# A change to a kernel

A Trainium2 kernel in Tile. Each change is traced through the code before it is run; then its result is given, and at the end why.

## The inputs

From the reference program:

~~~python
D_MODEL = 2048
BATCH = 1
SEQ = 256
DEPTH = 1
HEAD_DIM = 128
N_HEADS = D_MODEL // HEAD_DIM
N_HEADS_FOX = N_HEADS // 2
N_HEADS_DIL = N_HEADS - N_HEADS_FOX
D_FOX = N_HEADS_FOX * HEAD_DIM
D_DIL = N_HEADS_DIL * HEAD_DIM
D_MIX = D_FOX + D_DIL
SPLIT_SIZES = (D_FOX, D_FOX, D_FOX, N_HEADS_FOX, D_DIL, D_DIL, D_DIL)
SPLIT_POINTS = tuple(int(s) for s in np.cumsum(SPLIT_SIZES)[:-1])
N_IN = int(sum(SPLIT_SIZES))
D_FF = 4 * D_MODEL
Q_BLOCK = 128
DIL_PATTERNS = ((128, 1), (512, 4), (2048, 16))
DIL_BLOCK = 128
REL_BUCKETS = 32
REL_MAX_DISTANCE = 2048
NORM_EPS = 1e-6
NEG_INF = -1e30
kernel_name = "hymba_fox_dilated_hybrid"
_drawn_inputs = setup_inputs
def setup_inputs(seed: int = 0) -> dict:
    key = jax.random.key(seed)
    ks = jax.random.split(key, 12)
    f32 = jnp.float32
    return {
        "x": jax.random.normal(ks[0], (BATCH, SEQ, D_MODEL), f32),
        "norm1_g": 1.0 + 0.02 * jax.random.normal(ks[1], (DEPTH, D_MODEL), f32),
        "w_in": jax.random.normal(ks[2], (DEPTH, D_MODEL, N_IN), f32) * D_MODEL ** -0.5,
        "forget_b": jax.random.uniform(ks[3], (DEPTH, N_HEADS_FOX), f32, 1.0, 4.0),
        "rel_bias": 0.5 * jax.random.normal(ks[4], (REL_BUCKETS, N_HEADS_DIL), f32),
        "outnorm_a_g": 1.0 + 0.02 * jax.random.normal(ks[5], (DEPTH, D_FOX), f32),
        "outnorm_b_g": 1.0 + 0.02 * jax.random.normal(ks[6], (DEPTH, D_DIL), f32),
        "w_out": jax.random.normal(ks[7], (DEPTH, D_MIX, D_MODEL), f32) * D_MIX ** -0.5,
        "norm2_g": 1.0 + 0.02 * jax.random.normal(ks[8], (DEPTH, D_MODEL), f32),
        "w_mlp_in": jax.random.normal(ks[9], (DEPTH, D_MODEL, D_FF), f32) * D_MODEL ** -0.5,
        "w_mlp_out": jax.random.normal(ks[10], (DEPTH, D_FF, D_MODEL), f32) * D_FF ** -0.5,
        "final_norm_g": 1.0 + 0.02 * jax.random.normal(ks[11], (D_MODEL,), f32),
    }
def setup_inputs(seed=0):
    import zlib
    import numpy as np
    out = dict(_drawn_inputs(seed))
    spreads = {}
    factors = {'outnorm_a_g': 5.104, 'outnorm_b_g': 5.101, 'norm2_g': 3.784, 'final_norm_g': 2.908}
    for name, (base, spread) in spreads.items():
        noise = np.random.default_rng([zlib.crc32(name.encode()), seed]).standard_normal(out[name].shape)
        drawn = base * np.exp(spread * noise) if base else spread * noise
        out[name] = __import__('jax').numpy.asarray(drawn.astype(out[name].dtype))
    for name, factor in factors.items():
        out[name] = (out[name] * factor).astype(out[name].dtype)
    return out
~~~

## The kernel

This version passes the check below.

~~~python
import math
from contextlib import ExitStack
import numpy as np
import concourse.bass as bass
import concourse.tile as tile
from concourse import mybir
from concourse._compat import with_exitstack
from concourse.masks import make_identity
F32 = mybir.dt.float32
F32R = mybir.dt.float32r
BF16 = mybir.dt.bfloat16
AF = mybir.ActivationFunctionType
ALU = mybir.AluOpType
PSUM = bass.MemoryType.PSUM
DRAM = bass.MemoryType.DRAM
P = 128
D_MODEL = 2048
SEQ = 256
TB = SEQ // P
HD = 128
NH = 8
D_GRP = NH * HD
D_FF = 4 * D_MODEL
KT = D_MODEL // P
CW = 512
EPS = 1e-6
NEG = -1e30
BIG = 3e38
N_BUCKETS = 32
REL_MAX = 2048
PATTERNS = ((128, 1), (512, 4), (2048, 16))
RW = 3 * P
QSCALE = HD ** -0.5
LEAD = 3
LINE, NEAR, FAR = 64, 8, 56
TURNED = "qku"
WARM, WARM2 = 8, 1
def _constants():
    i = np.arange(P)
    upto = (i[:, None] <= i[None, :]).astype(np.float32)
    after = (i[:, None] > i[None, :]).astype(np.float32)
    tri = np.where(i[None, :] <= i[:, None], 0.0, NEG).astype(np.float32)
    head = (i[:, None] % 32 == np.arange(NH)[None, :]).astype(np.float32)
    pack = np.concatenate([after, -upto, np.zeros((P, P), np.float32), tri, head], axis=1)
    dist = np.arange(RW) - 127
    d = np.maximum(dist, 0)
    exact = N_BUCKETS // 2
    df = np.maximum(d.astype(np.float32), np.float32(1.0))
    large = exact + (
        np.log(df / np.float32(exact)) / np.float32(math.log(REL_MAX / exact)) * np.float32(N_BUCKETS - exact)
    ).astype(np.int32)
    bucket = np.where(d < exact, d, np.minimum(large, N_BUCKETS - 1))
    count = np.zeros(RW, np.int64)
    for window, dil in PATTERNS:
        count += (dist >= 0) & (dist % dil == 0) & (dist <= window)
    pick = np.zeros((N_BUCKETS + 1, RW), np.float32)
    pick[bucket, np.arange(RW)] = 1.0
    pick[N_BUCKETS] = np.where(count > 0, np.log(np.maximum(count, 1)), NEG)
    return np.ascontiguousarray(pack), pick
@with_exitstack
def kernel_body(
    ctx: ExitStack,
    tc: tile.TileContext,
    x: bass.AP,
    norm1_g: bass.AP,
    w_in: bass.AP,
    forget_b: bass.AP,
    rel_bias: bass.AP,
    outnorm_a_g: bass.AP,
    outnorm_b_g: bass.AP,
    w_out: bass.AP,
    norm2_g: bass.AP,
    w_mlp_in: bass.AP,
    w_mlp_out: bass.AP,
    final_norm_g: bass.AP,
    pack: bass.AP,
    pick: bass.AP,
    out: bass.AP,
):
    nc = tc.nc
    x2d = x.rearrange("b (t p) d -> p (b t) d", p=P)
    o2d = out.rearrange("b (t p) d -> p (b t) d", p=P)
    w_in, w_out, w_up, w_down = w_in[0], w_out[0], w_mlp_in[0], w_mlp_out[0]
    lead_in = ctx.enter_context(tc.tile_pool(name="lead_in", bufs=1))
    one = ctx.enter_context(tc.tile_pool(name="one", bufs=1))
    two = ctx.enter_context(tc.tile_pool(name="two", bufs=2))
    wraw = ctx.enter_context(tc.tile_pool(name="wraw", bufs=4))
    wsplit = ctx.enter_context(tc.tile_pool(name="wsplit", bufs=LEAD + 1))
    wide = ctx.enter_context(tc.tile_pool(name="wide", bufs=1))
    few = ctx.enter_context(tc.tile_pool(name="few", bufs=1))
    psum = ctx.enter_context(tc.tile_pool(name="psum", bufs=2, space=PSUM))
    dram = ctx.enter_context(tc.tile_pool(name="dram", bufs=1, space=DRAM))
    ctx.enter_context(tc.manual_schedule())
    chunks = []
    HALF = D_GRP // 2
    q_a, k_a, v_a = 0, D_GRP, 2 * D_GRP
    q_b, k_b, v_b = (3 * D_GRP + NH + i * D_GRP for i in range(3))
    groups = [(v_a, q_a, k_a, 1, 0), (v_a, q_a, k_a, 0, 0), (v_b, q_b, k_b, 0, 1), (v_b, q_b, k_b, 1, 1)]
    for g, (vc, qc, kc, half, kind) in enumerate(groups):
        for what, c0 in (("q", qc), ("v", vc), ("k", kc)):
            cols = CW + NH if (g == 0 and what == "v") else CW
            chunks.append((what, g, w_in, 0, c0 + half * HALF, cols, KT))
    for kind in range(2):
        for c in range(D_MODEL // CW):
            chunks.append(("o", (kind, c), w_out, kind * D_GRP, c * CW, CW, D_GRP // P))
    ROUNDS = D_FF // D_MODEL
    for r in range(ROUNDS):
        for c in range(4):
            chunks.append(("u", (r, c), w_up, 0, r * D_MODEL + c * CW, CW, KT))
        for c in range(4):
            chunks.append(("d", (r, c), w_down, r * D_MODEL, c * CW, CW, KT))
    steps, last_slot = [], {}
    for ci, (what, key, w, r0, c0, cols, kts) in enumerate(chunks):
        for s in range(kts // 2):
            steps.append((ci, s))
        last_slot[what, key] = 2 * len(steps) - 1
    raws, splits, forget_w = {}, {}, {}
    def load(i):
        if i >= len(steps) or steps[i][1] % 2 or (steps[i][0], steps[i][1] // 2) in raws:
            return
        ci, s = steps[i]
        _, _, w, r0, c0, cols, _ = chunks[ci]
        t = wraw.tile([P, 4, CW + NH], F32, name="raw")
        src = w[r0 + s * 256:r0 + s * 256 + 512, c0:c0 + cols].rearrange("(k p) c -> p k c", p=P)
        raws[ci, s // 2] = t
        if i == 0:
            return t, src
        n = 2 if i == 2 else 4
        for k in range(0, 4, n):
            nc.sync.dma_start(t[:, k:k + n, :cols], src[:, k:k + n])
    def split(i, j0=0, n=2):
        if i >= len(steps):
            return
        if j0:
            return split_rows(i, j0, n)
        ci, s = steps[i]
        t = raws[ci, s // 2][:, 2 * (s % 2):2 * (s % 2) + 2, :]
        if ci == len(chunks) - 1 and s < 4:
            hi, lo = (a[:, 4 * s:4 * s + 4, :].rearrange("p (k j) s -> p k (j s)", k=2) for a in (aT_hi, aT_lo))
        else:
            b = FAR if chunks[ci][0] in TURNED else NEAR
            hi, lo = (
                wsplit.tile([P, 2 * CW + LINE], F32R, name=n)[:, b:b + 2 * CW].rearrange("p (j c) -> p j c", j=2)
                for n in ("whi", "wlo")
            )
        if chunks[ci][5] > CW:
            f = wsplit.tile([P, 2, 2 * NH], F32R, name="wf")
            fh, fl = f[:, :, :NH], f[:, :, NH:]
            nc.gpsimd.tensor_copy(fh, t[:, :, CW:])
            nc.gpsimd.tensor_tensor(fl, t[:, :, CW:], fh.bitcast(F32), op=ALU.subtract)
            forget_w[i] = f
        splits[i] = (hi, lo)
        split_rows(i, j0, n)
    def split_rows(i, j, n):
        ci, s = steps[i]
        hi, lo = (a[:, j:j + n, :] for a in splits[i])
        t = raws[ci, s // 2][:, 2 * (s % 2) + j:2 * (s % 2) + j + n, :CW]
        nc.scalar.activation(hi, t, AF.Copy)
        nc.vector.tensor_tensor(lo, t, hi.bitcast(F32), op=ALU.subtract)
    xs = one.tile([P, TB, D_MODEL], F32, name="xs")
    grow = one.tile([48, P], F32, name="grow")
    ident = one.tile([P, P], F32, name="ident")
    zeros = two.tile([P, CW], F32, name="nat")
    warm = zeros[:, :CW // 2].bitcast(BF16)
    half_t = few.tile([P, TB], F32, name="half_t")
    ones = few.tile([P, 1], F32, name="ones")
    nc.vector.memset(zeros[:, :CW // 2], 0.0)
    nc.vector.memset(half_t, -0.5)
    nc.vector.memset(ones, 1.0)
    make_identity(nc, ident)
    def load_x(c0, c1):
        nc.sync.dma_start(xs[:, :, c0 * P:c1 * P], x2d[:, :, c0 * P:c1 * P])
    raw0, src0 = load(0)
    nc.sync.dma_start(raw0[:, 0, :CW], src0[:, 0, :])
    load_x(0, 2)
    nc.sync.dma_start(grow[0:16], norm1_g[0].rearrange("(k p) -> k p", p=P))
    nc.sync.dma_start(raw0[:, 1, :CW], src0[:, 1, :])
    load_x(2, 4)
    nc.sync.dma_start(raw0[:, 2:4, :CW], src0[:, 2:4, :])
    for c in range(1, 4):
        load_x(4 * c, 4 * c + 4)
        load(2 * c)
    fb = few.tile([P, NH], F32, name="fb")
    relx = few.tile([N_BUCKETS + 1, NH], F32, name="relx")
    nc.vector.memset(relx, 1.0)
    pk = few.tile([P, 4 * P + NH], F32, name="pk")
    pick_sb = two.tile([P, RW], F32, name="pr")[:N_BUCKETS + 1]
    def small_loads():
        for g, r0, r1 in ((norm2_g, 16, 32), (outnorm_a_g, 32, 40), (outnorm_b_g, 40, 48)):
            nc.sync.dma_start(grow[r0:r1], g[0].rearrange("(k p) -> k p", p=P))
        nc.sync.dma_start(fb, bass.AP(tensor=forget_b.tensor, offset=forget_b.offset, ap=[[0, P], [1, NH]]))
        nc.sync.dma_start(relx[:N_BUCKETS], rel_bias)
        nc.sync.dma_start(pk, pack)
        nc.sync.dma_start(pick_sb, pick)
    mask = pk[:, 2 * P:4 * P]
    head = pk[:, 4 * P:]
    gcat = one.tile([P, TB, P], F32R, name="gcat")
    pw = psum.tile([P, 512], F32, name="sc")
    def idle_products(n):
        for _ in range(n):
            nc.tensor.matmul(pw, warm[:, :P], warm, start=True, stop=True)
    nc.scalar.activation(ones, ones, AF.Copy)
    gT = lead_in.tile([P, 96], F32, name="gT")[:, :48]
    def gains(k0, k1):
        p = psum.tile([P, 512], F32, name="tr")
        nc.tensor.transpose(p[:, :k1], grow[:k1], ident[:k1, :k1])
        nc.vector.tensor_copy(gT[:, k0:k1], p[:, k0:k1])
    wide.tile([P, NEAR], F32, name="ahead")
    aT_hi = wide.tile([P, KT, SEQ], F32R, name="aT_hi")
    aT_lo = wide.tile([P, KT, SEQ], F32R, name="aT_lo")
    def split_psum(hi, lo, src, scale=None):
        if scale is None:
            nc.scalar.activation(hi, src, AF.Copy)
            nc.vector.tensor_tensor(lo, src, hi.bitcast(F32), op=ALU.subtract)
        else:
            nc.scalar.activation(hi, src, AF.Copy, scale=scale)
            nc.vector.scalar_tensor_tensor(
                lo, src, scale, hi.bitcast(F32), op0=ALU.mult, op1=ALU.subtract
            )
    def to_features(kt0, gain, n=2):
        p = psum.tile([P, 512], F32, name="tr")
        for j in range(n):
            for t in range(TB):
                c = (kt0 + j) * P
                nc.tensor.transpose(p[:, j * SEQ + t * P:j * SEQ + (t + 1) * P], xs[:, t, c:c + P], ident)
        for j in range(n):
            kt = kt0 + j
            split_psum(aT_hi[:, kt, :], aT_lo[:, kt, :], p[:, j * SEQ:(j + 1) * SEQ], gT[:, gain + kt:gain + kt + 1])
    def rsqrt(dst, ssq, n):
        w = dst.shape[1]
        v = few.tile([P, TB], F32, name="rs_v", bufs=2)[:, :w]
        t = few.tile([P, TB], F32, name="rs_t", bufs=2)[:, :w]
        nc.vector.tensor_scalar(v, ssq, 1.0 / n, EPS, op0=ALU.mult, op1=ALU.add)
        nc.gpsimd.tensor_tensor(dst, v, half_t[:, :w], op=ALU.pow)
        nc.vector.tensor_tensor(t, dst, dst, op=ALU.mult)
        nc.vector.tensor_tensor(t, t, v, op=ALU.mult)
        nc.vector.tensor_scalar(t, t, -0.5, 1.5, op0=ALU.mult, op1=ALU.add)
        nc.vector.tensor_tensor(dst, dst, t, op=ALU.mult)
    ssq1 = few.tile([P, TB, 4], F32, name="ssq1")
    ssq1s = few.tile([P, TB], F32, name="ssq1s")
    rstd1 = few.tile([P, TB], F32, name="rstd1")
    def first_squares(t, c):
        unused = yT_hi[:, 2 * (4 * t + c):2 * (4 * t + c) + 2, :].rearrange("p k s -> p (k s)")
        xc = xs[:, t, c * CW:(c + 1) * CW]
        if t == 0:
            nc.scalar.activation(unused, xc, AF.Square, accum_out=ssq1[:, t, c:c + 1])
        else:
            nc.vector.tensor_tensor_reduce(unused, xc, xc, 1.0, 0.0, ALU.mult, ALU.add, ssq1[:, t, c:c + 1])
    def first_norm():
        nc.vector.tensor_reduce(ssq1s, ssq1, axis=mybir.AxisListType.X, op=ALU.add)
        rsqrt(rstd1, ssq1s, D_MODEL)
    accs = {}
    def operands(what, key):
        if what == "o":
            return yT_hi, yT_lo, key[0] * NH
        if what == "d":
            return hT_hi, hT_lo, 0
        return aT_hi, aT_lo, 0
    def product(acc, a, kt, t, w, j, cols, go, end):
        (ah, al, base), (hi, lo) = a, w
        xh, xl = (p[:, base + kt, t * P:(t + 1) * P] for p in (ah, al))
        nc.tensor.matmul(acc, xh, hi[:, j, cols], start=go, stop=False)
        nc.tensor.matmul(acc, xl, hi[:, j, cols], start=False, stop=False)
        nc.tensor.matmul(acc, xh, lo[:, j, cols], start=False, stop=end)
    def turned_product(ci, i, j, kt, kts):
        if kt == 0:
            accs[ci] = [psum.tile([P, CW], F32, name="acc", bufs=4) for _ in range(2)]
        hi, lo = splits[i]
        terms = ((hi, aT_hi), (hi, aT_lo), (lo, aT_hi))
        for b in range(4):
            acc = accs[ci][b // 2][:, b % 2 * SEQ:(b % 2 + 1) * SEQ]
            for n, (w, a) in enumerate(terms):
                nc.tensor.matmul(acc, w[:, j, b * P:(b + 1) * P], a[:, kt, :],
                                 start=kt == 0 and b % 2 == 0 and n == 0, stop=kt == kts - 1 and n == 2,
                                 skip_group_check=True)
    def products(i, j):
        ci, s = steps[i]
        what, key, _, _, _, cols, kts = chunks[ci]
        kt = 2 * s + j
        if what in TURNED:
            return turned_product(ci, i, j, kt, kts)
        if kt == 0:
            accs[ci] = [psum.tile([P, CW], F32, name="acc", bufs=4) for _ in range(TB)]
            if cols > CW:
                accs["f"] = psum.tile([P, 512], F32, name="sc")
        a = operands(what, key)
        go, end = kt == 0, kt == kts - 1
        for t in range(TB):
            product(accs[ci][t], a, kt, t, splits[i], j, slice(0, CW), go, end)
        if cols > CW:
            for n, part in enumerate(a[:2]):
                nc.tensor.matmul(accs["f"][:2 * NH, :SEQ], forget_w[i][:, j], part[:, kt, :],
                                 start=go and n == 0, stop=end and n == 1)
    side = {}
    def at(i, f, *a):
        side.setdefault(i, []).append((f, a))
    logf = few.tile([P, TB, NH], F32, name="logf")
    lf_hi, lf_lo = (
        two.tile([P, 3 * P], F32R, name=n)[:, :2 * P].rearrange("p (t q h) -> p t q h", t=TB, q=4)
        for n in ("p_hi", "p_lo")
    )
    nc.gpsimd.memset(lf_hi.bitcast(F32), 0.0)
    nc.gpsimd.memset(lf_lo.bitcast(F32), 0.0)
    fTs = []
    def drain_f():
        fTs.append(two.tile([P, CW], F32, name="nat")[:2 * NH, :SEQ])
        nc.vector.tensor_copy(fTs[0], accs.pop("f")[:2 * NH, :SEQ])
    def forget_gates():
        f = psum.tile([P, 512], F32, name="tr")
        for t in range(TB):
            nc.tensor.transpose(f[:, 2 * t * NH:2 * (t + 1) * NH], fTs[0][:, t * P:(t + 1) * P], ident[:2 * NH, :2 * NH])
        z = few.tile([P, TB, NH], F32, name="fz")
        e = few.tile([P, TB, NH], F32, name="fe")
        u = few.tile([P, TB, NH], F32, name="fu")
        d = few.tile([P, TB, NH], F32, name="fd")
        n = few.tile([P, TB, NH], F32, name="fn")
        for t in range(TB):
            for k, add in enumerate((fb, z[:, t, :])):
                nc.vector.scalar_tensor_tensor(
                    z[:, t, :], f[:, (2 * t + k) * NH:(2 * t + k + 1) * NH], rstd1[:, t:t + 1], add,
                    op0=ALU.mult, op1=ALU.add,
                )
        nc.scalar.activation(e, z, AF.Abs)
        nc.scalar.activation(e, e, AF.Exp, scale=-1.0)
        nc.vector.tensor_scalar(u, e, 1.0, None, op0=ALU.add)
        nc.vector.tensor_scalar(d, u, 1.0, None, op0=ALU.subtract)
        nc.vector.tensor_scalar(n, d, 0.0, None, op0=ALU.is_equal)
        nc.vector.tensor_tensor(d, d, n, op=ALU.add)
        nc.vector.reciprocal(d, d)
        nc.scalar.activation(u, u, AF.Ln)
        nc.vector.tensor_tensor(u, u, d, op=ALU.mult)
        nc.vector.tensor_tensor(u, u, n, op=ALU.add)
        nc.vector.tensor_tensor(u, u, e, op=ALU.mult)
        nc.vector.scalar_tensor_tensor(logf, z, 0.0, u, op0=ALU.min, op1=ALU.subtract)
        split_psum(lf_hi[..., :NH], lf_lo[..., :NH], logf[:, :, None, :].to_broadcast([P, TB, 4, NH]))
    gate_s = one.tile([P, SEQ], F32R, name="gate_s")
    gate_t = one.tile([P, SEQ], F32R, name="gate_t")
    def gate_sums():
        m = psum.tile([P, 512], F32, name="tr")
        for t in range(TB):
            for n, lf in enumerate((lf_hi, lf_lo)):
                nc.tensor.matmul(m[:, t * P:(t + 1) * P], lf[:, t].rearrange("p q h -> p (q h)"), gcat[:, t],
                                 start=n == 0, stop=n == 1)
        m = m[:, :SEQ]
        nc.scalar.activation(gate_t, m, AF.Copy)
        nc.vector.tensor_tensor(gate_s, m, gate_t.bitcast(F32), op=ALU.subtract)
        nc.scalar.activation(gate_t[32:64], gate_s[32:64].bitcast(F32), AF.Copy)
        nc.vector.tensor_scalar(gate_s[96:128], gate_s[96:128].bitcast(F32), -1.0, None, op0=ALU.mult)
        nc.vector.tensor_scalar(gate_s[64:96], gate_t[64:96].bitcast(F32), -1.0, None, op0=ALU.mult)
        nc.vector.memset(gate_s[:64].bitcast(F32), 1.0)
        nc.vector.memset(gate_t[64:128].bitcast(F32), 1.0)
    relT = one.tile([P, NH, SEQ], F32, name="relT")
    rel_d = dram.tile([NH, RW], F32, name="rel_d")
    def rel_row():
        p = psum.tile([P, 512], F32, name="sc")
        nc.tensor.matmul(p[:NH, :RW], relx, pick_sb, start=True, stop=True)
        row = two.tile([P, RW], F32, name="neg")[:NH]
        nc.vector.tensor_copy(row, p[:NH, :RW])
        nc.gpsimd.dma_start(rel_d, row)
    def rel_back():
        nc.gpsimd.dma_start(
            yT_lo[:, NH:, :].bitcast(F32), bass.AP(tensor=rel_d.tensor, offset=rel_d.offset, ap=[[1, P], [RW, NH], [1, SEQ]])
        )
    def rel_turn():
        back = yT_lo[:, NH:, :].bitcast(F32)
        nc.gpsimd.tensor_copy(relT, bass.AP(tensor=back.tensor, offset=back.offset + SEQ - 1,
                                            ap=[back.ap[0], back.ap[1], [-1, SEQ]]))
    qkv = {}
    yT_hi = wide.tile([P, 2 * NH, SEQ], F32R, name="big_hi")
    yT_lo = wide.tile([P, 2 * NH, SEQ], F32R, name="big_lo")
    def drain_v(g, ci):
        acc = accs.pop(ci)
        vh = one.tile([P, TB, CW], F32R, name="v_hi")
        vl = one.tile([P, TB, CW], F32R, name="v_lo")
        for t in range(TB):
            split_psum(vh[:, t, :], vl[:, t, :], acc[t], rstd1[:, t:t + 1])
        qkv[g, "v"] = (vh, vl)
    rows1 = one.tile([P, SEQ], F32, name="rows1")
    def first_norm_rows():
        d = two.tile([P, CW], F32, name="nat")
        square = d[:, SEQ:SEQ + P]
        nc.gpsimd.memset(square, 1.0)
        p = psum.tile([P, 512], F32, name="tr")
        for t in range(TB):
            nc.vector.tensor_scalar(d[:, t * P:(t + 1) * P], ident, rstd1[:, t:t + 1], None, op0=ALU.mult)
        nc.tensor.matmul(p[:, :SEQ], square, d[:, :SEQ], start=True, stop=True)
        nc.scalar.activation(rows1, p[:, :SEQ], AF.Copy)
    def drain_qk(g, what, ci, half):
        if half == 0:
            qkv[g, what] = [one.tile([P, 4, SEQ], F32R, name=what + n) for n in ("_hi", "_lo")]
        th, tl = qkv[g, what]
        acc = accs[ci][half]
        n = two.tile([P, CW], F32, name="nat")
        nc.vector.scalar_tensor_tensor(
            n.rearrange("p (h s) -> p h s", h=2), acc.rearrange("p (h s) -> p h s", h=2),
            QSCALE if what == "q" else 1.0, rows1[:, None, :].to_broadcast([P, 2, SEQ]),
            op0=ALU.mult, op1=ALU.mult,
        )
        split_psum(
            th[:, 2 * half:2 * half + 2, :].rearrange("p h s -> p (h s)"),
            tl[:, 2 * half:2 * half + 2, :].rearrange("p h s -> p (h s)"), n,
        )
    decay = {}
    def decay_of(hd):
        decay[hd] = two.tile([P, SEQ], F32R, name="gate_h", bufs=1)
        nc.gpsimd.tensor_scalar(
            decay[hd], gate_t.bitcast(F32), head[:, hd:hd + 1], 1.0, op0=ALU.mult, op1=ALU.mult
        )
    probs, turned = {}, {}
    def scores(g, h):
        half, kind = groups[g][3:]
        hd = half * 4 + h
        qh, ql = qkv[g, "q"]
        kh, kl = qkv[g, "k"]
        s = psum.tile([P, 512], F32, name="sc")
        terms = ((qh, kh), (qh, kl), (ql, kh))
        spans = ((0, 0, P), (1, P, 3 * P))
        for t, c0, c1 in spans:
            if kind == 0:
                nc.tensor.matmul(s[:, c0:c1], gate_s[:, t * P:(t + 1) * P], decay[hd][:, :c1 - c0],
                                 start=True, stop=False)
            for n, (q, k) in enumerate(terms):
                nc.tensor.matmul(
                    s[:, c0:c1], q[:, h, t * P:(t + 1) * P], k[:, h, :c1 - c0],
                    start=n == 0 and kind == 1, stop=n == 2,
                )
        decay.pop(hd, None)
        neg = two.tile([P, 3 * P], F32, name="neg")
        pr = two.tile([P, 3 * P], F32, name="pr")
        st = few.tile([P, 3, TB], F32, name="st", bufs=2)
        for t, c0, c1 in spans:
            add = (mask if kind == 0 else relT[:, hd])[:, SEQ - (c1 - c0):]
            nc.vector.tensor_tensor_reduce(
                neg[:, c0:c1], s[:, c0:c1], add, -1.0, BIG, ALU.add, ALU.min, st[:, 0, t:t + 1]
            )
        for t, c0, c1 in spans:
            nc.scalar.activation(
                pr[:, c0:c1], neg[:, c0:c1], AF.Exp, bias=st[:, 0, t:t + 1], scale=-1.0,
                accum_out=st[:, 1, t:t + 1],
            )
        nc.vector.reciprocal(st[:, 2, :], st[:, 1, :])
        for t, c0, c1 in spans:
            nc.vector.tensor_scalar(pr[:, c0:c1], pr[:, c0:c1], st[:, 2, t:t + 1], None, op0=ALU.mult)
        probs[g, h] = pr
    def turn_probs(g, h):
        pr = probs.pop((g, h))
        p = psum.tile([P, 512], F32, name="tr")
        for j in range(3):
            nc.tensor.transpose(p[:, j * P:(j + 1) * P], pr[:, j * P:(j + 1) * P], ident)
        ph = two.tile([P, 3 * P], F32R, name="p_hi")
        pl = two.tile([P, 3 * P], F32R, name="p_lo")
        split_psum(ph, pl, p[:, :3 * P])
        turned[g, h] = (ph, pl)
    sq = [one.tile([P, SEQ], F32, name=f"sq{k}") for k in range(2)]
    seen = [0, 0]
    def values(g, h):
        half, kind = groups[g][3:]
        hd = kind * NH + half * 4 + h
        vh, vl = qkv[g, "v"]
        ph, pl = turned.pop((g, h))
        y = psum.tile([P, 512], F32, name="sc")
        terms = ((vh, ph), (vh, pl), (vl, ph))
        for t, c0, c1, o0 in ((0, 0, SEQ, 0), (1, SEQ, 3 * P, P)):
            for n, (v, p) in enumerate(terms):
                nc.tensor.matmul(
                    y[:, o0:SEQ], v[:, t, h * P:(h + 1) * P], p[:, c0:c1],
                    start=t == 0 and n == 0, stop=t == 1 and n == 2,
                )
        first = seen[kind] == 0
        s = sq[kind] if first else two.tile([P, SEQ], F32, name="sqt", bufs=1)
        nc.scalar.activation(s, y[:, :SEQ], AF.Square)
        if not first:
            nc.gpsimd.tensor_tensor(sq[kind], sq[kind], s, op=ALU.add)
        split_psum(yT_hi[:, hd, :], yT_lo[:, hd, :], y[:, :SEQ], gT[:, 32 + hd:33 + hd])
        seen[kind] += 1
    rstdo = [few.tile([P, TB], F32, name=f"rstdo{k}") for k in range(2)]
    def group_norm(kind):
        p = psum.tile([P, 512], F32, name="tr")
        for t in range(TB):
            nc.tensor.matmul(p[:, t:t + 1], sq[kind][:, t * P:(t + 1) * P], ones, start=t == 0, stop=t == 1,
                             skip_group_check=True)
        rsqrt(rstdo[kind], p[:, :TB], D_GRP)
    ssq2 = few.tile([P, TB, 4], F32, name="ssq2")
    ssq2s = few.tile([P, TB], F32, name="ssq2s")
    rstd2 = few.tile([P, TB], F32, name="rstd2")
    rstd2sq = few.tile([P, TB], F32, name="rstd2sq")
    def drain_o(kind, c, ci):
        acc = accs.pop(ci)
        for t in range(TB):
            xc = xs[:, t, c * CW:(c + 1) * CW]
            nc.vector.scalar_tensor_tensor(xc, acc[t], rstdo[kind][:, t:t + 1], xc, op0=ALU.mult, op1=ALU.add)
            if kind == 1:
                unused = two.tile([P, CW], F32, name="nat")
                nc.scalar.activation(unused, xc, AF.Square, accum_out=ssq2[:, t, c:c + 1])
    def second_norm():
        nc.vector.tensor_reduce(ssq2s, ssq2, axis=mybir.AxisListType.X, op=ALU.add)
        rsqrt(rstd2, ssq2s, D_MODEL)
        nc.vector.tensor_tensor(rstd2sq, rstd2, rstd2, op=ALU.mult)
    hT_hi, hT_lo = yT_hi, yT_lo
    def drain_u(c, ci):
        acc = accs.pop(ci)
        for half in range(2):
            h = two.tile([P, CW], F32, name="nat")
            nc.scalar.activation(h, acc[half], AF.Relu)
            nc.vector.tensor_tensor(h, h, h, op=ALU.mult)
            k0 = 4 * c + 2 * half
            split_psum(
                hT_hi[:, k0:k0 + 2, :].rearrange("p k s -> p (k s)"),
                hT_lo[:, k0:k0 + 2, :].rearrange("p k s -> p (k s)"), h,
            )
    gf = relT.rearrange("p h s -> p (h s)")
    ssq3 = few.tile([P, TB, 5], F32, name="ssq3")
    ssq3s = few.tile([P, TB], F32, name="ssq3s")
    rstd3 = few.tile([P, TB], F32, name="rstd3")
    def load_gf():
        nc.sync.dma_start(
            gf, bass.AP(tensor=final_norm_g.tensor, offset=final_norm_g.offset, ap=[[0, P], [1, D_MODEL]])
        )
    def drain_d(r, c, ci):
        for t in range(TB):
            add_down(accs[ci][t], t, slice(c * CW, (c + 1) * CW), c if r == ROUNDS - 1 else None)
    def add_down(acc, t, cs, n):
        nc.vector.scalar_tensor_tensor(
            xs[:, t, cs], acc[:, :cs.stop - cs.start], rstd2sq[:, t:t + 1], xs[:, t, cs], op0=ALU.mult, op1=ALU.add
        )
        if n is not None:
            unused = two.tile([P, CW], F32, name="nat")
            unused, xc, total = unused[:, :cs.stop - cs.start], xs[:, t, cs], ssq3[:, t, n:n + 1]
            if cs.stop < D_MODEL:
                nc.scalar.activation(unused, xc, AF.Square, accum_out=total)
                put_gain(t, cs)
            else:
                nc.vector.tensor_tensor_reduce(unused, xc, xc, 1.0, 0.0, ALU.mult, ALU.add, total)
    def put_gain(t, cs):
        nc.vector.tensor_tensor(xs[:, t, cs], xs[:, t, cs], gf[:, cs], op=ALU.mult)
    def sum_before(t, n):
        s = ssq3s[:, t:t + 1]
        nc.vector.tensor_reduce(s, ssq3[:, t, :n], axis=mybir.AxisListType.X, op=ALU.add)
        nc.vector.tensor_scalar(s, s, D_MODEL * EPS, None, op0=ALU.add)
    def finish(t, n, cs):
        r, s = rstd3[:, t:t + 1], ssq3s[:, t:t + 1]
        v = few.tile([P, 1], F32, name="fi_v", bufs=2)
        u = few.tile([P, 1], F32, name="fi_u", bufs=2)
        ru = few.tile([P, 1], F32, name="fi_ru", bufs=2)
        nc.vector.tensor_scalar(v, ssq3[:, t, n:n + 1], s, 1.0 / D_MODEL, op0=ALU.add, op1=ALU.mult)
        nc.gpsimd.tensor_tensor(r, v, half_t[:, :1], op=ALU.pow)
        put_gain(t, cs)
        nc.vector.scalar_tensor_tensor(u, r, v, r, op0=ALU.mult, op1=ALU.mult)
        nc.vector.tensor_scalar(u, u, -0.5, 1.5, op0=ALU.mult, op1=ALU.add)
        nc.gpsimd.tensor_tensor(ru, r, u, op=ALU.mult)
        for c, (a, b) in enumerate(((0, 384), (384, 896), (896, 1408), (1408, 2048))):
            xc = xs[:, t, a:b]
            if c == 1:
                nc.scalar.activation(xc, xc, AF.Copy, scale=ru)
            else:
                nc.vector.tensor_scalar(xc, xc, r, u, op0=ALU.mult, op1=ALU.mult)
            nc.sync.dma_start(o2d[:, t, a:b], xc)
    def last_chunk(done):
        ci = len(chunks) - 1
        what, key, _, _, _, _, kts = chunks[ci]
        i0 = len(steps) - kts // 2
        c0 = D_MODEL - CW
        for t, a, b, n in ((0, 0, CW, 3), (1, 0, CW // 2, 3), (1, CW // 2, CW, 4)):
            acc = psum.tile([P, CW], F32, name="acc", bufs=4)
            for kt in range(kts):
                if t == 0 and kt % 2 == 0:
                    split(done + 1 + kt // 2)
                product(acc[:, :b - a], operands(what, key), kt, t, splits[i0 + kt // 2], kt % 2, slice(a, b),
                        kt == 0, kt == kts - 1)
                if t == 0:
                    run_side(2 * i0 + kt)
            if b == CW:
                sum_before(t, n)
            add_down(acc, t, slice(c0 + a, c0 + b), n)
            if b == CW:
                finish(t, n, slice(c0 + a, c0 + b))
    def run_side(n):
        for f, a in side.get(n, []):
            f(*a)
    for ci, (what, key, *_rest) in enumerate(chunks[:-1]):
        e = last_slot[what, key]
        if what == "v":
            at(e, drain_v, key, ci)
            if key == 0:
                at(e, drain_f)
                at(e + 2, forget_gates)
                at(e + 6, gate_sums)
                at(e + 4, rel_row)
                at(e + 5, rel_back)
                at(e + 55, rel_turn)
        elif what in "qk":
            late = 14 if what == "q" else 0
            at(e + late, drain_qk, key, what, ci, 0)
            at(e + late + 1, drain_qk, key, what, ci, 1)
            if what == "k":
                kind = groups[key][4]
                for h in range(4):
                    n = e + 6 + 4 * h
                    if kind == 0:
                        at(n - 3, decay_of, groups[key][3] * 4 + h)
                    at(n, scores, key, h)
                    at(n + 6, turn_probs, key, h)
                    at(n + 11, values, key, h)
                    if h == 3 and key % 2:
                        at(n + 13, group_norm, kind)
        elif what == "o":
            at(e, drain_o, *key, ci)
            if key[0] == 1:
                at(e + 2, to_features, 4 * key[1], 16)
                at(e + 3, to_features, 4 * key[1] + 2, 16)
                if key[1] == 3:
                    at(e + 4, second_norm)
        elif what == "u":
            at(e, drain_u, key[1], ci)
        else:
            at(e, drain_d, *key, ci)
            if key == (ROUNDS - 1, 0):
                at(e - 8, load_gf)
    idle_products(WARM)
    split(0, 0, 1)
    gains(0, 16)
    to_features(0, 0, 1)
    split(0, 1, 1)
    to_features(1, 0, 1)
    idle_products(WARM2)
    at(0, split, 1)
    at(0, to_features, 2, 0, 1)
    at(0, to_features, 3, 0, 1)
    for k in range(4, KT):
        at(k - 3, to_features, k, 0, 1)
    for i, n in enumerate((1, 3, 4, 6, 8, 10, 12, 13, 15)):
        at(n, split, i + 2)
    for c in range(4):
        for t in range(TB):
            at(3 * c + 4 + t, first_squares, t, c)
    at(9, small_loads)
    at(15, first_norm)
    at(19, first_norm_rows)
    at(20, gains, 16, 48)
    at(21, nc.vector.tensor_copy, gcat, pk[:, :2 * P].rearrange("p (t s) -> p t s", t=TB))
    ahead = 2 * LEAD + 1
    final = len(steps) - KT // 2
    upto = {final - 4: final, final - 3: final + 1, final - 2: final + 3, final - 1: final + 5}
    done = 10
    for i in range(final):
        if i:
            load(i + ahead)
        for k in range(done + 1, upto.get(i, i + LEAD) + 1):
            split(k)
            load(k + LEAD + 2)
            done = k
        for j in range(2):
            products(i, j)
            run_side(2 * i + j)
    last_chunk(done)
_INS = ['x', 'norm1_g', 'w_in', 'forget_b', 'rel_bias', 'outnorm_a_g', 'outnorm_b_g', 'w_out', 'norm2_g',
        'w_mlp_in', 'w_mlp_out', 'final_norm_g']
_OUTS = [((1, 256, 2048), 'float32')]
def kernel(**inputs):
    import numpy as _np
    import concourse.bacc as _bacc
    import concourse.tile as _tile
    from concourse import mybir as _mybir
    from concourse.bass_utils import run_bass_kernel_spmd as _run
    nc = _bacc.Bacc("TRN2", target_bir_lowering=False, num_devices=1)
    arrays, args = {}, []
    consts = dict(zip(("pack", "pick"), _constants()))
    for name in _INS + list(consts):
        a = _np.ascontiguousarray(consts[name] if name in consts else inputs[name])
        arrays[f"in_{name}_dram"] = a
        args.append(nc.dram_tensor(f"in_{name}_dram", a.shape, _mybir.dt.from_np(a.dtype), kind="ExternalInput").ap())
    for i, (shape, dtype) in enumerate(_OUTS):
        dt = _mybir.dt.from_np(_np.dtype(dtype))
        args.append(nc.dram_tensor(f"out_{i}_dram", shape, dt, kind="ExternalOutput").ap())
    with _tile.TileContext(nc) as tc:
        kernel_body(tc, *args)
    r = _run(nc, [arrays], core_ids=[0])
    got = tuple(r.results[0][f"out_{i}_dram"] for i in range(len(_OUTS)))
    return got[0]
~~~

## The check

Each version is built for the chip and then run in the instruction-level simulator with its race detector on. The run must end, and the outputs must be finite and agree with the reference within bounds. A version can fail by a data race, a semaphore race, a deadlock, NaN or inf, wrong values, a read of memory that it has not written, or a refusal by the build. The simulator fills memory that was never written with NaN and refuses most reads of bytes that still belong to an earlier tile. Tile gives a tile its slot at its first write; tiles of one tag take their slots in the order in which the code first writes them, while other ready work may be reordered; a deadlock over slots is found when the kernel is built. The race detector takes semaphore waits and drains, with what follows from them, as order. Queue order serves between TensorE's matmuls and transposes, except in the row-tile case below; on another engine it does not order a compute instruction's write after an earlier compute instruction's read, whatever the distance. It also counts as data races, when nothing orders them, two engines on one PSUM bank and 32-partition quadrant, reads included; two matmuls from different row tiles of one tiling mode into one bank and quadrant; and two Pool instructions in which different Q7 cores both read or both write the same 16 partitions, the cores being counted from each operand's start partition. A wait on an engine's compute instruction covers its earlier compute instructions. Most reads of SBUF or PSUM bytes last written under another tensor's name are refused, padding included.

## Change 1, to the kernel above

~~~diff
--- before.py
+++ after.py
@@ -41,7 +41,7 @@
     after = (i[:, None] > i[None, :]).astype(np.float32)
     tri = np.where(i[None, :] <= i[:, None], 0.0, NEG).astype(np.float32)
     head = (i[:, None] % 32 == np.arange(NH)[None, :]).astype(np.float32)
-    pack = np.concatenate([after, -upto, np.zeros((P, P), np.float32), tri, head], axis=1)
+    pack = np.concatenate([np.zeros((P, P), np.float32), tri, head, after, -upto], axis=1)
     dist = np.arange(RW) - 127
     d = np.maximum(dist, 0)
     exact = N_BUCKETS // 2
@@ -183,17 +183,19 @@
     fb = few.tile([P, NH], F32, name="fb")
     relx = few.tile([N_BUCKETS + 1, NH], F32, name="relx")
     nc.vector.memset(relx, 1.0)
-    pk = few.tile([P, 4 * P + NH], F32, name="pk")
+    pk = few.tile([P, 2 * P + NH], F32, name="pk")
+    sums = two.tile([P, CW], F32, name="nat")[:, :2 * P]
     pick_sb = two.tile([P, RW], F32, name="pr")[:N_BUCKETS + 1]
     def small_loads():
         for g, r0, r1 in ((norm2_g, 16, 32), (outnorm_a_g, 32, 40), (outnorm_b_g, 40, 48)):
             nc.sync.dma_start(grow[r0:r1], g[0].rearrange("(k p) -> k p", p=P))
         nc.sync.dma_start(fb, bass.AP(tensor=forget_b.tensor, offset=forget_b.offset, ap=[[0, P], [1, NH]]))
         nc.sync.dma_start(relx[:N_BUCKETS], rel_bias)
-        nc.sync.dma_start(pk, pack)
+        nc.sync.dma_start(pk, pack[:, :2 * P + NH])
+        nc.sync.dma_start(sums, pack[:, 2 * P + NH:])
         nc.sync.dma_start(pick_sb, pick)
-    mask = pk[:, 2 * P:4 * P]
-    head = pk[:, 4 * P:]
+    mask = pk[:, :2 * P]
+    head = pk[:, 2 * P:]
     gcat = one.tile([P, TB, P], F32R, name="gcat")
     pw = psum.tile([P, 512], F32, name="sc")
     def idle_products(n):
@@ -291,6 +293,9 @@
             for n, part in enumerate(a[:2]):
                 nc.tensor.matmul(accs["f"][:2 * NH, :SEQ], forget_w[i][:, j], part[:, kt, :],
                                  start=go and n == 0, stop=end and n == 1)
+    def settle():
+        p = psum.tile([P, 512], F32, name="tr")
+        nc.tensor.transpose(p[:, :P], ident, ident)
     side = {}
     def at(i, f, *a):
         side.setdefault(i, []).append((f, a))
@@ -402,7 +407,7 @@
         )
     decay = {}
     def decay_of(hd):
-        decay[hd] = two.tile([P, SEQ], F32R, name="gate_h", bufs=1)
+        decay[hd] = two.tile([P, SEQ], F32R, name="gate_h")
         nc.gpsimd.tensor_scalar(
             decay[hd], gate_t.bitcast(F32), head[:, hd:hd + 1], 1.0, op0=ALU.mult, op1=ALU.mult
         )
@@ -581,6 +586,7 @@
         e = last_slot[what, key]
         if what == "v":
             at(e, drain_v, key, ci)
+            at(e, settle)
             if key == 0:
                 at(e, drain_f)
                 at(e + 2, forget_gates)
@@ -589,20 +595,24 @@
                 at(e + 5, rel_back)
                 at(e + 55, rel_turn)
         elif what in "qk":
-            late = 14 if what == "q" else 0
-            at(e + late, drain_qk, key, what, ci, 0)
-            at(e + late + 1, drain_qk, key, what, ci, 1)
+            for half in range(2):
+                late = half if what == "k" else (2 if key else 5) + 5 * half
+                at(e + late, drain_qk, key, what, ci, half)
             if what == "k":
                 kind = groups[key][4]
                 for h in range(4):
-                    n = e + 6 + 4 * h
+                    n = e + 6 + 7 * (h // 2)
                     if kind == 0:
                         at(n - 3, decay_of, groups[key][3] * 4 + h)
                     at(n, scores, key, h)
-                    at(n + 6, turn_probs, key, h)
-                    at(n + 11, values, key, h)
-                    if h == 3 and key % 2:
-                        at(n + 13, group_norm, kind)
+                if key < 3:
+                    at(e + 6, settle)
+                for h in range(4):
+                    at(e + 20 + 7 * (h // 2), values, key, h)
+                for h in range(4):
+                    at(e + 13 + 7 * (h // 2), turn_probs, key, h)
+                if key % 2:
+                    at(e + 29, group_norm, kind)
         elif what == "o":
             at(e, drain_o, *key, ci)
             if key[0] == 1:
@@ -614,6 +624,8 @@
             at(e, drain_u, key[1], ci)
         else:
             at(e, drain_d, *key, ci)
+            if key[1] == 3:
+                at(e, settle)
             if key == (ROUNDS - 1, 0):
                 at(e - 8, load_gf)
     idle_products(WARM)
@@ -637,7 +649,7 @@
     at(15, first_norm)
     at(19, first_norm_rows)
     at(20, gains, 16, 48)
-    at(21, nc.vector.tensor_copy, gcat, pk[:, :2 * P].rearrange("p (t s) -> p t s", t=TB))
+    at(18, nc.vector.tensor_copy, gcat, sums.rearrange("p (t s) -> p t s", t=TB))
     ahead = 2 * LEAD + 1
     final = len(steps) - KT // 2
     upto = {final - 4: final, final - 3: final + 1, final - 2: final + 3, final - 1: final + 5}
~~~

### Trace

1. Hunks in order.
 - `pack` columns become zeros, tri, head, after, -upto.
 - `pk` shrinks to 264 columns. New `sums` is a 256-column view of tag `nat` (2 slots). `small_loads` issues two DMAs for the pack. `mask` and `head` are re-indexed.
 - `settle` takes a PSUM tile of tag `tr` (2 banks) and transposes `ident` into it.
 - `gate_h` goes from 1 slot to 2.
 - `settle` is added at the end of v chunks.
 - The q drains move earlier. Scores, turns and values now run in pairs, and `group_norm` moves to e+29.
 - `settle` is added after each down round's fourth chunk.
 - The `gcat` copy moves from side slot 21 to 18 and reads `sums`.

2. Constants. The old pack was after 0:128, -upto 128:256, zeros, tri 256:512, head 512:520. The new one has zeros and tri at 0:256, head at 256:264, after and -upto at 264:520. `pk` takes `pack[:, :264]`, so `mask = pk[:, :2 * P]` is zeros|tri and `head = pk[:, 2 * P:]` has 8 columns. `sums` takes 264:520, which is 256 columns, and the rearrange to t=2, s=128 gives gcat[0]=after, gcat[1]=-upto as before. Values are unchanged.

3. Space. `pk` goes from 2080 to 1056 bytes per partition, 1024 less. `gate_h` is 256 × 4 = 1024 bytes, once more. Both `pk` sizes are multiples of 32, so the sum is level. PSUM stays at acc 4, sc 2, tr 2, which is 8 banks.

4. Tag `nat`, by first write. `zeros` is memset at the start. `sums` is written by DMA at side slot 9, `d` of `first_norm_rows` at 19, then q halves at 20 and 25, and `fTs[0]` at 31. `zeros` is last read by `idle_products(WARM2)`, before slot 0. `d` takes its slot. The q half at 20 takes the slot of `sums`, whose only reader is the `gcat` copy at 18. That copy precedes the drain on VectorE, so VectorE does not wait for its own later work. The copy waits for a DMA. Could that DMA sit behind a load waiting for VectorE work past 18? Loads issued before side slot 9 go up to `load(10)` at i=3, which needs raw 1 freed by splits 2 and 3, run at slots 1 and 3. No cycle. The copy reads only the 256 columns written, under the same tile.

5. q drains. Group 0: q covers slots 0..15, v 16..31, k 32..47. The drains sit at 20 and 25. `rows1` is written at 19 from `rstd1` of slot 15, so it is ready. The k chunk takes the q accumulators at slot 32, after 25. Group 1: q ends at 63, with drains at 65 and 70. `q_hi` has one slot, and the last reader of group 0's q is `scores` at 47+13=60. Good. Group 2: drains at 113 and 118, group 1's last scores at 108. Group 3: 161 and 166 against 156. Accumulators for k of group 1 are taken at 80, after 70.

6. v and k tiles. `drain_v` for group 1 runs at 79, and group 0's values at 67 and 74. Group 2: 127 against 115, 122. Group 3: 175 against 163, 170. The k drains at 95, 143 and 191 come after scores at 60, 108 and 156. These orders hold.

7. Gates. `decay_of` h=0,1 runs at e+3, scores 0,1 at e+6, decay 2,3 at e+10, scores 2,3 at e+13. Two live tiles, two slots. The first `decay_of` is at 50, and `gate_t` is written at 37. `head` comes from the DMA at 9. The operands are SBUF on GpSimd, all starting at partition 0, so each core keeps its own 16 partitions.

8. Tag `p_hi`/`p_lo`. Turns 0,1 run at e+13. At e+20 the list holds values 0,1 first, because that loop registers first, then turns 2,3. Two slots are freed before they are wanted. Values 2,3 run at e+27.

9. Tag `pr`, two slots. At e+6, scores 0 and 1 take both. At e+13 the list reads scores 2, scores 3, turn_probs 0, turn_probs 1. So the Exp that first writes pr2 comes in the code before the transposes that last read pr0. Is this a cycle?
 - ScalarE: Exp of scores 2 waits for the TensorE transposes of pr0.
 - TensorE: before those transposes stand the score products of 2 and 3. They need q, k, gates, and `sc` banks last used by scores 0 and 1, whose readers are the VectorE reduces of e+6.
 - The transposes also need a `tr` bank. `settle` at e+6 has no reader and frees at its own completion. Earlier `tr` tiles are drained in their own functions.
 - VectorE: the reduce into neg2 needs Exp 0, done at e+6. Its `reciprocal` waits for Exp 2, and only that engine stalls.
 TensorE waits on nothing from ScalarE or VectorE of scores 2 or 3, so the transposes run, pr0 frees, and Exp 2 follows. Exp 3 likewise waits for the transposes of turn 1, whose `tr` bank is the other one and does not need turn 0's split. With queues kept in order per engine there is no cycle.
 What remains is whether the build, under `tc.manual_schedule()`, accepts a first write whose slot is freed by later code on another engine. The printed lines do not show the body of that call. The old spacing (scores 2 at e+14, turn 0 at e+12) never asked for this. If the whole list is taken strictly one by one, this point is a slot deadlock.

10. `settle`. `nc.tensor.transpose(p[:, :P], ident, ident)` is fp32 into an fp32 tile, like `to_features`. It writes its own bank after the previous reader's release. The PSUM page of the Trainium skill says that different banks do not collide, so products in `acc` banks are untouched. No accumulation group is open in a `tr` bank at any settle: `gate_sums`, `first_norm_rows` and `group_norm` open and close theirs within one call. At slot 31 settle stands between `drain_v` and `drain_f`, and the gate accumulator is in `sc`.

11. Group norms and output. `group_norm` runs at 95+29=124 after values at 122, and at 220 after values at 218. `sq[kind]` is complete in both. `o` chunks of kind 0 start at 192 and drain from 199, and kind 1 starts at 224 with its first drain at 231. All are covered.

12. The relative bias. `rel_back` at 36 and `rel_turn` at 86 use `yT_lo[:, NH:]`. Values of groups 0 and 1 write heads 0..7 only. Kind 1 values start at 163, and `relT` is first read by scores at 149. No new overlap.

13. Weighing. Data, reuse order, space and banks all close. The riskiest new access is the first write of `pr` for h=2 at e+13, closed by the fact that the transposes in `turn_probs(g, 0)` wait for nothing behind that Exp. A build-time slot deadlock there is the only serious alternative. The forecast is a pass, with that doubt kept.

Verdict before the run: it passes the check (chance of passing: 66 in 100).

### Result

The version passed the check. It also gave the right result on a Trainium2 chip.

## Why change 1 passed

A near version read memory that it had not written, or went out of bounds:

~~~text
RuntimeError: Attempt to read data for sbuf tensor rows1_140 (id: 36) accessed memory that's uninitialized
~~~

From that version to this one:

~~~diff
--- before.py
+++ after.py
@@ -597,18 +597,19 @@
         elif what in "qk":
             for half in range(2):
-                at(e + (2 + 5 * half if what == "q" else half), drain_qk, key, what, ci, half)
+                late = half if what == "k" else (2 if key else 5) + 5 * half
+                at(e + late, drain_qk, key, what, ci, half)
             if what == "k":
                 kind = groups[key][4]
-                for pair in range(2):
-                    n = e + 6 + 7 * pair
-                    for h in (2 * pair, 2 * pair + 1):
-                        if kind == 0:
-                            at(n - 3, decay_of, groups[key][3] * 4 + h)
-                        at(n, scores, key, h)
-                        at(n + 14, values, key, h)
-                    for h in (2 * pair, 2 * pair + 1):
-                        at(n + 7, turn_probs, key, h)
-                    if pair == 0 and key < 3:
-                        at(n, settle)
+                for h in range(4):
+                    n = e + 6 + 7 * (h // 2)
+                    if kind == 0:
+                        at(n - 3, decay_of, groups[key][3] * 4 + h)
+                    at(n, scores, key, h)
+                if key < 3:
+                    at(e + 6, settle)
+                for h in range(4):
+                    at(e + 20 + 7 * (h // 2), values, key, h)
+                for h in range(4):
+                    at(e + 13 + 7 * (h // 2), turn_probs, key, h)
                 if key % 2:
                     at(e + 29, group_norm, kind)
~~~

The rule comes from the code: side functions run in slot order, and `rows1` must be written before `drain_qk` multiplies by it. It is written only by `first_norm_rows`, registered with `at(19, first_norm_rows)`. The q chunk of group 0 ends at slot 15. The old `late = 14` put its drains at 29 and 30, a wide margin. The change pulls them forward, and `(2 if key else 5) + 5 * half` gives 20 and 25, so the first drain follows the write by one slot.

The near version used `2 + 5 * half` for every group. Its group 0 drains fell at 17 and 22. The one at 17 reads `rows1` before slot 19, which is the message: uninitialized `rows1_140`. Groups 1 to 3 may use 2, since `rows1` is written once and stays.

The other tight places also hold. `gcat` is copied at 18, after the DMA into `sums` is issued at 9 and before the q drain at 20 takes that `nat` slot. At e+13 `scores` for h=2 comes before `turn_probs` for h=0 on the two `pr` slots. The Exp that writes the new `pr` waits for transposes, and nothing ahead of them on TensorE waits for that Exp. The build accepted this order.

The trace in hindsight. The forecast was right. Step 5 decided it: "drains sit at 20 and 25", with `rows1` written at 19, is exactly the margin the near version lacks, though step 13 ranked `pr` as riskier. Recounted, the slots in steps 4 to 8, 11 and 12 agree with the code. One false item, in step 1: "after each down round's fourth chunk"; the registering loop runs over `chunks[:-1]`, so only rounds 0, 1 and 2 get that `settle`, not the last. Step 9 left open how the unprinted body of `tc.manual_schedule()` treats a slot freed by later code on another engine; the pass settles that doubt for this order.

To carry over. When a drain is moved earlier in a slot schedule, compare its new slot for the first group with the slot that writes each one-time operand such as `rows1`; later groups do not show the problem.
